# Second-layer feed-forward by seven products: engine and order of the activation pair sums, and the place of the gate's Silu

A Trainium2 kernel in Tile, reviewed for correctness before it was run.

## The reference

~~~python
import jax
import jax.numpy as jnp
from jax import lax
import numpy as np
D_MODEL = 1024
BATCH = 1
SEQ = 512
DEPTH = 2
GRID_W = 64
CTX_LEN = 256
N_MIXERS = 2
N_ATTN_LAYERS = (DEPTH + N_MIXERS - 1) // N_MIXERS
N_RET_LAYERS = DEPTH // N_MIXERS
HEAD_DIM = 64
N_HEADS = D_MODEL // HEAD_DIM
N_KV_HEADS = N_HEADS // 4
GQA_GROUP = N_HEADS // N_KV_HEADS
WINDOW = 128
ATTN_BLOCK = 128
ATTN_PROJ = (N_HEADS + 2 * N_KV_HEADS) * HEAD_DIM
RET_HEADS = D_MODEL // 256
RET_QK_DIM = D_MODEL // RET_HEADS
RET_V_DIM = 2 * D_MODEL // RET_HEADS
RET_VWIDTH = 2 * D_MODEL
RET_CHUNK = 128
RET_PROJ = 2 * D_MODEL + 2 * RET_VWIDTH
D_FF = -(-8 * D_MODEL // (3 * 256)) * 256
ROPE_BASE = 10000.0
EPS = 1e-6
NEG_INF = -1e30
kernel_name = 'hybrid_swa_sink_retention_dit'
def rms_norm(x, g):
    xf = x.astype(jnp.float32)
    y = xf * lax.rsqrt(jnp.mean(xf * xf, axis=-1, keepdims=True) + EPS)
    return (y * g.astype(jnp.float32)).astype(x.dtype)
def modulate(h, shift, scale):
    return h * (1 + scale) + shift
def grid_positions(n):
    rows = n // GRID_W
    row = jnp.broadcast_to(jnp.arange(rows, dtype=jnp.int32)[:, None], (rows, GRID_W)).reshape(n)
    col = jnp.broadcast_to(jnp.arange(GRID_W, dtype=jnp.int32)[None, :], (rows, GRID_W)).reshape(n)
    return row, col
def rope_tables(n, head_dim):
    row, col = grid_positions(n)
    axis_dim = head_dim // 2
    inv = ROPE_BASE ** (-jnp.arange(0, axis_dim, 2, dtype=jnp.float32) / axis_dim)
    ang_r = row.astype(jnp.float32)[:, None] * inv
    ang_c = col.astype(jnp.float32)[:, None] * inv
    return jnp.cos(ang_r), jnp.sin(ang_r), jnp.cos(ang_c), jnp.sin(ang_c)
def rotate_axis(x, cos, sin):
    x1, x2 = jnp.split(x, 2, axis=-1)
    cos = cos[:, None, :]
    sin = sin[:, None, :]
    return jnp.concatenate([x1 * cos - x2 * sin, x1 * sin + x2 * cos], axis=-1)
def rope_2d(x, tables):
    cos_r, sin_r, cos_c, sin_c = tables
    xr, xc = jnp.split(x.astype(jnp.float32), 2, axis=-1)
    out = jnp.concatenate([rotate_axis(xr, cos_r, sin_r), rotate_axis(xc, cos_c, sin_c)], axis=-1)
    return out.astype(x.dtype)
def swiglu(h, w_in, w_out):
    gate, up = jnp.split(h @ w_in, 2, axis=-1)
    return (jax.nn.silu(gate) * up) @ w_out
def windowed_gqa_sink(h_x, h_c, w_qkv, q_gain, k_gain, sink, w_o, need_ctx_out):
    B, S, _ = h_x.shape
    L = h_c.shape[1]
    nb = S // ATTN_BLOCK
    band = ATTN_BLOCK + 2 * WINDOW
    scale = HEAD_DIM ** -0.5
    qd = N_HEADS * HEAD_DIM
    kvd = N_KV_HEADS * HEAD_DIM
    tables = rope_tables(S, HEAD_DIM)
    sink_g = sink.astype(jnp.float32).reshape(N_KV_HEADS, GQA_GROUP)[None, :, :, None, None]
    q_x, k_x, v_x = jnp.split(h_x @ w_qkv, [qd, qd + kvd], axis=-1)
    q_x = rope_2d(rms_norm(q_x.reshape(B, S, N_HEADS, HEAD_DIM), q_gain), tables)
    q_x = q_x.reshape(B, S, N_KV_HEADS, GQA_GROUP, HEAD_DIM)
    k_x = rope_2d(rms_norm(k_x.reshape(B, S, N_KV_HEADS, HEAD_DIM), k_gain), tables)
    v_x = v_x.reshape(B, S, N_KV_HEADS, HEAD_DIM)
    k_c, v_c = jnp.split(h_c @ w_qkv[:, qd:], 2, axis=-1)
    k_c = rms_norm(k_c.reshape(B, L, N_KV_HEADS, HEAD_DIM), k_gain)
    v_c = v_c.reshape(B, L, N_KV_HEADS, HEAD_DIM)
    pad = ((0, 0), (WINDOW, WINDOW), (0, 0), (0, 0))
    k_pad = jnp.pad(k_x, pad)
    v_pad = jnp.pad(v_x, pad)
    r_idx = jnp.arange(ATTN_BLOCK, dtype=jnp.int32)[:, None]
    n_idx = jnp.arange(band, dtype=jnp.int32)[None, :]
    in_window = (n_idx >= r_idx) & (n_idx - r_idx <= 2 * WINDOW)
    def block(b):
        start = b * ATTN_BLOCK
        qb = lax.dynamic_slice_in_dim(q_x, start, ATTN_BLOCK, axis=1)
        kb = lax.dynamic_slice_in_dim(k_pad, start, band, axis=1)
        vb = lax.dynamic_slice_in_dim(v_pad, start, band, axis=1)
        key_pos = start - WINDOW + n_idx
        valid = in_window & (key_pos >= 0) & (key_pos < S)
        s_ctx = jnp.einsum('bqkgd,bnkd->bkgqn', qb, k_c, preferred_element_type=jnp.float32) * scale
        s_loc = jnp.einsum('bqkgd,bnkd->bkgqn', qb, kb, preferred_element_type=jnp.float32) * scale
        s_loc = jnp.where(valid, s_loc, NEG_INF)
        sink_col = jnp.broadcast_to(sink_g, s_ctx.shape[:-1] + (1,))
        p = jax.nn.softmax(jnp.concatenate([s_ctx, s_loc, sink_col], axis=-1), axis=-1).astype(vb.dtype)
        return (jnp.einsum('bkgqn,bnkd->bqkgd', p[..., :L], v_c)
                + jnp.einsum('bkgqn,bnkd->bqkgd', p[..., L:L + band], vb))
    o_x = jnp.moveaxis(lax.map(block, jnp.arange(nb, dtype=jnp.int32)), 0, 1).reshape(B, S, qd)
    out_x = o_x @ w_o
    out_c = None
    if need_ctx_out:
        q_c = rms_norm((h_c @ w_qkv[:, :qd]).reshape(B, L, N_HEADS, HEAD_DIM), q_gain)
        q_c = q_c.reshape(B, L, N_KV_HEADS, GQA_GROUP, HEAD_DIM)
        s_c = jnp.einsum('bqkgd,bnkd->bkgqn', q_c, k_c, preferred_element_type=jnp.float32) * scale
        sink_col = jnp.broadcast_to(sink_g, s_c.shape[:-1] + (1,))
        p_c = jax.nn.softmax(jnp.concatenate([s_c, sink_col], axis=-1), axis=-1).astype(v_c.dtype)
        o_c = jnp.einsum('bkgqn,bnkd->bqkgd', p_c[..., :L], v_c)
        out_c = o_c.reshape(B, L, qd) @ w_o
    return out_c, out_x
def retention_chunked(q, k, v, log_gamma, state0):
    B, T, H, _ = q.shape
    nc = T // RET_CHUNK
    pos = jnp.arange(RET_CHUNK, dtype=jnp.float32)
    diff = pos[:, None] - pos[None, :]
    intra = jnp.where(diff >= 0, jnp.exp(log_gamma[:, None, None] * jnp.maximum(diff, 0.0)), 0.0)
    q_decay = jnp.exp(log_gamma[None, :] * (pos + 1.0)[:, None])[None, :, :, None]
    k_decay = jnp.exp(log_gamma[None, :] * (RET_CHUNK - 1.0 - pos)[:, None])[None, :, :, None]
    chunk_decay = jnp.exp(log_gamma * RET_CHUNK)[None, :, None, None]
    def to_chunks(a):
        return jnp.moveaxis(a.reshape(B, nc, RET_CHUNK, H, a.shape[-1]), 1, 0)
    def step(state, inp):
        qc, kc, vc = inp
        scores = jnp.einsum('bnhd,bmhd->bhnm', qc, kc) * intra
        inner = jnp.einsum('bhnm,bmhe->bnhe', scores, vc)
        cross = jnp.einsum('bnhd,bhde->bnhe', qc, state) * q_decay
        new_state = state * chunk_decay + jnp.einsum('bmhd,bmhe->bhde', kc * k_decay, vc)
        return new_state, inner + cross
    state, out = lax.scan(step, state0, (to_chunks(q), to_chunks(k), to_chunks(v)))
    return jnp.moveaxis(out, 0, 1).reshape(B, T, H, v.shape[-1]), state
def retention_final_state(k, v, log_gamma):
    T = k.shape[1]
    pos = jnp.arange(T, dtype=jnp.float32)
    decay = jnp.exp(log_gamma[None, :] * (T - 1.0 - pos)[:, None])[None, :, :, None]
    return jnp.einsum('bthd,bthe->bhde', k * decay, v)
def bidir_retention(h_x, h_c, w_qkvg, decay_logit, gn_gain, w_o, need_ctx_out):
    B, S, _ = h_x.shape
    L = h_c.shape[1]
    qk = RET_HEADS * RET_QK_DIM
    f32 = jnp.float32
    tables = rope_tables(S, RET_QK_DIM)
    log_g = jax.nn.log_sigmoid(decay_logit.astype(f32))
    k_scale = RET_QK_DIM ** -0.5
    q_x, k_x, v_x, g_x = jnp.split(h_x @ w_qkvg, [qk, 2 * qk, 2 * qk + RET_VWIDTH], axis=-1)
    q_x = rope_2d(q_x.reshape(B, S, RET_HEADS, RET_QK_DIM), tables).astype(f32)
    k_x = rope_2d(k_x.reshape(B, S, RET_HEADS, RET_QK_DIM), tables).astype(f32) * k_scale
    v_x = v_x.reshape(B, S, RET_HEADS, RET_V_DIM).astype(f32)
    k_c, v_c = jnp.split(h_c @ w_qkvg[:, qk:2 * qk + RET_VWIDTH], [qk], axis=-1)
    k_c = k_c.reshape(B, L, RET_HEADS, RET_QK_DIM).astype(f32) * k_scale
    v_c = v_c.reshape(B, L, RET_HEADS, RET_V_DIM).astype(f32)
    def flip(a):
        return jnp.flip(a, axis=1)
    def gated_out(o, g):
        mu = jnp.mean(o, axis=-1, keepdims=True)
        var = jnp.mean(jnp.square(o - mu), axis=-1, keepdims=True)
        y = ((o - mu) * lax.rsqrt(var + EPS)).reshape(o.shape[0], o.shape[1], RET_VWIDTH) * gn_gain.astype(f32)
        return (jax.nn.silu(g) * y.astype(g.dtype)) @ w_o
    out_c = None
    if need_ctx_out:
        q_c = (h_c @ w_qkvg[:, :qk]).reshape(B, L, RET_HEADS, RET_QK_DIM).astype(f32)
        g_c = h_c @ w_qkvg[:, 2 * qk + RET_VWIDTH:]
        zero_state = jnp.zeros((B, RET_HEADS, RET_QK_DIM, RET_V_DIM), f32)
        oc_f, state_f = retention_chunked(q_c, k_c, v_c, log_g[0], zero_state)
        oc_b, state_b = retention_chunked(flip(q_c), flip(k_c), flip(v_c), log_g[1], zero_state)
        out_c = gated_out(oc_f + flip(oc_b), g_c)
    else:
        state_f = retention_final_state(k_c, v_c, log_g[0])
        state_b = retention_final_state(flip(k_c), flip(v_c), log_g[1])
    ox_f, _ = retention_chunked(q_x, k_x, v_x, log_g[0], state_f)
    ox_b, _ = retention_chunked(flip(q_x), flip(k_x), flip(v_x), log_g[1], state_b)
    out_x = gated_out(ox_f + flip(ox_b), g_x)
    return out_c, out_x
def setup_inputs(seed: int = 0) -> dict:
    key = jax.random.key(seed)
    ks = jax.random.split(key, 19)
    f32 = jnp.float32
    def nrm(k, shape, scale):
        return jax.random.normal(k, shape, f32) * scale
    gamma = 1.0 - 2.0 ** (-5.0 - np.arange(RET_HEADS))
    decay_init = jnp.asarray(np.log(gamma / (1.0 - gamma)), dtype=f32)
    return {
        'x': nrm(ks[0], (BATCH, SEQ, D_MODEL), 1.0),
        'c': nrm(ks[1], (BATCH, D_MODEL), 1.0),
        'ctx': nrm(ks[2], (BATCH, CTX_LEN, D_MODEL), 1.0),
        'c_ctx': nrm(ks[3], (D_MODEL,), 1.0),
        'ada_w': nrm(ks[4], (DEPTH, D_MODEL, 6 * D_MODEL), 0.5 * D_MODEL ** -0.5),
        'ada_b': nrm(ks[5], (DEPTH, 6 * D_MODEL), 0.02),
        'norm1_g': 1.0 + nrm(ks[6], (DEPTH, D_MODEL), 0.02),
        'norm2_g': 1.0 + nrm(ks[7], (DEPTH, D_MODEL), 0.02),
        'ffn_w_in': nrm(ks[8], (DEPTH, D_MODEL, 2 * D_FF), D_MODEL ** -0.5),
        'ffn_w_out': nrm(ks[9], (DEPTH, D_FF, D_MODEL), D_FF ** -0.5),
        'attn_w_qkv': nrm(ks[10], (N_ATTN_LAYERS, D_MODEL, ATTN_PROJ), D_MODEL ** -0.5),
        'attn_q_norm': 1.0 + nrm(ks[11], (N_ATTN_LAYERS, HEAD_DIM), 0.02),
        'attn_k_norm': 1.0 + nrm(ks[12], (N_ATTN_LAYERS, HEAD_DIM), 0.02),
        'attn_sink': nrm(ks[13], (N_ATTN_LAYERS, N_HEADS), 0.5),
        'attn_w_o': nrm(ks[14], (N_ATTN_LAYERS, N_HEADS * HEAD_DIM, D_MODEL), (N_HEADS * HEAD_DIM) ** -0.5),
        'ret_w_qkvg': nrm(ks[15], (N_RET_LAYERS, D_MODEL, RET_PROJ), D_MODEL ** -0.5),
        'ret_decay_logit': decay_init[None, None, :] + nrm(ks[16], (N_RET_LAYERS, 2, RET_HEADS), 0.01),
        'ret_gn_g': 1.0 + nrm(ks[17], (N_RET_LAYERS, RET_VWIDTH), 0.02),
        'ret_w_o': nrm(ks[18], (N_RET_LAYERS, RET_VWIDTH, D_MODEL), RET_VWIDTH ** -0.5),
    }
def reference(x, c, ctx, c_ctx, ada_w, ada_b, norm1_g, norm2_g, ffn_w_in, ffn_w_out,
              attn_w_qkv, attn_q_norm, attn_k_norm, attn_sink, attn_w_o,
              ret_w_qkvg, ret_decay_logit, ret_gn_g, ret_w_o):
    c_act = jax.nn.silu(c)[:, None, :]
    cc_act = jax.nn.silu(c_ctx)[None, None, :]
    y_ctx = ctx
    for i in range(DEPTH):
        need_ctx_out = i < DEPTH - 1
        mx = jnp.split(c_act @ ada_w[i] + ada_b[i], 6, axis=-1)
        mc = jnp.split(cc_act @ ada_w[i] + ada_b[i], 6, axis=-1)
        h_x = modulate(rms_norm(x, norm1_g[i]), mx[0], mx[1])
        h_c = modulate(rms_norm(y_ctx, norm1_g[i]), mc[0], mc[1])
        j = i // N_MIXERS
        if i % N_MIXERS == 0:
            out_c, out_x = windowed_gqa_sink(h_x, h_c, attn_w_qkv[j], attn_q_norm[j], attn_k_norm[j],
                                             attn_sink[j], attn_w_o[j], need_ctx_out)
        else:
            out_c, out_x = bidir_retention(h_x, h_c, ret_w_qkvg[j], ret_decay_logit[j], ret_gn_g[j],
                                           ret_w_o[j], need_ctx_out)
        x = x + mx[2] * out_x
        x = x + mx[5] * swiglu(modulate(rms_norm(x, norm2_g[i]), mx[3], mx[4]), ffn_w_in[i], ffn_w_out[i])
        if need_ctx_out:
            y_ctx = y_ctx + mc[2] * out_c
            y_ctx = y_ctx + mc[5] * swiglu(modulate(rms_norm(y_ctx, norm2_g[i]), mc[3], mc[4]),
                                           ffn_w_in[i], ffn_w_out[i])
    return x
_drawn_inputs = setup_inputs
def setup_inputs(seed=0):
    import zlib
    import numpy as np
    out = dict(_drawn_inputs(seed))
    spreads = {}
    factors = {'norm1_g': 7.681,
     'norm2_g': 6.412,
     'attn_q_norm': 8.0,
     'attn_k_norm': 8.0,
     'attn_sink': 8.0,
     'ret_gn_g': 8.0}
    for name, (base, spread) in spreads.items():
        noise = np.random.default_rng([zlib.crc32(name.encode()), seed]).standard_normal(out[name].shape)
        drawn = base * np.exp(spread * noise) if base else spread * noise
        out[name] = jnp.asarray(drawn.astype(out[name].dtype))
    for name, factor in factors.items():
        out[name] = (out[name] * factor).astype(out[name].dtype)
    return out
~~~

## The kernel before

This version gave wrong values:

~~~text
output 0 (1, 512, 1024): relative error 4.898e-01 (under 2e-2 is asked for); farthest at (0, 241, 460): -81.04130554199219 for 39.17317199707031
~~~

Parts that the change does not touch are left out, as marked.

~~~python
import math
from contextlib import ExitStack
import concourse.bass as bass
import concourse.tile as tile
from concourse import mybir
from concourse._compat import with_exitstack
F32 = mybir.dt.float32
F32R = mybir.dt.float32r
BF16 = mybir.dt.bfloat16
AF = mybir.ActivationFunctionType
ALU = mybir.AluOpType
P = 128
D = 1024
KT = D // P
SX = 512
SC = 256
HD = 64
NH = 16
NKV = 4
DFF = 2816
FT = DFF // P
PAIRS = FT // 2
TURN = [p + PAIRS * j for p in range(PAIRS) for j in range(2)]
ROW = 2048
FO_BATCHES = (6, 5)
GU_FIRST, GU_BATCHES = 3, (5, 5, 5, 4)
RH = 4
EPS = 1e-6
UNITS = (4, 5, 8, 6)
WO_ADA = [(0, d) for d in range(8)]
SPLIT_AT = (2, 4)
HALVES = (slice(0, 256), slice(256, 512))
C_ADAB = 0
C_G = C_ADAB + 96
C_QG = C_G + 32
C_KG = C_QG + 1
C_SINK = C_KG + 1
C_DEC = C_SINK + 16
C_GN = C_DEC + 8
C_EPS = C_GN + 16
C_C = C_EPS + 1
N_SMALL = C_C + 16
NM = 7
PRB = 9
TTB = 8
@with_exitstack
def dit_kernel(ctx, tc, xT, cT, crow, small, consts, masks, tabs0, tabs1, jtab, adaQ, adaN, adaT, wst, wgu, wfo, wgu1, wfo1, out):
    nc = tc.nc
    mult, add, sub = ALU.mult, ALU.add, ALU.subtract
    PSUM = bass.MemoryType.PSUM
    NTOK = (SX, SC)
    grid = ctx.enter_context(tc.tile_pool(name="grid", bufs=1, side="right"))
    nc.vector.memset(grid.tile([P, 56], F32, name="off_grid"), 0.0)
    cp = ctx.enter_context(tc.tile_pool(name="cp", bufs=1, reuse_waits="tile"))
    rp = ctx.enter_context(tc.tile_pool(name="rp", bufs=1, reuse_waits="tile"))
    psJ = ctx.enter_context(tc.tile_pool(name="psJ", bufs=1, reuse_waits="tile", space=PSUM))
    def T(pool, cols, tag, bufs, dt=F32):
        return pool.tile([P, cols], dt, tag=tag, bufs=bufs, name=tag)
    def pj(n=512):
        return T(psJ, 512, "pj", 2)[:, :n]
    sm_t = cp.tile([P, N_SMALL], F32, name="small_sb")
    cst = cp.tile([P, 256], F32, name="const_sb")
    nc.sync.dma_start(sm_t, small)
    ident, bd = cst[:, 0:128], cst[:, 128:256]
    ones = cp.tile([P, P], F32, name="ones_sb")
    nc.gpsimd.memset(ones, 1.0)
    eps = sm_t[:, C_EPS:C_EPS + 1]
    mods = {(l, s): cp.tile([P, 6, 8], F32, name=f"mod{l}{s}") for l in range(2) for s in range(2)}
    acol = {(l, s, w): cp.tile([P, 8], F32, name=f"acol{l}{s}{w}")
            for l, s, w in ((0, 0, 0), (0, 1, 0), (0, 0, 1), (0, 1, 1), (1, 0, 0), (1, 1, 0), (1, 0, 1))}
    gm2 = cp.tile([P, 32], F32, name="gm2")
    nc.vector.tensor_scalar(gm2, sm_t[:, C_G:C_G + 32], -2.0, None, op0=mult)
    qk_gain = cp.tile([P, 2], F32, name="qk_gain")
    nc.vector.tensor_scalar(qk_gain[:, 0:1], sm_t[:, C_QG:C_QG + 1], -0.25, None, op0=mult)
    nc.vector.tensor_scalar(qk_gain[:, 1:2], sm_t[:, C_KG:C_KG + 1], -2.0, None, op0=mult)
    nsink = cp.tile([P, NH], F32, name="nsink")
    nc.vector.tensor_scalar(nsink, sm_t[:, C_SINK:C_SINK + NH], -1.0, None, op0=mult)
    order = mybir.DependencyInfo(mybir.DependencyClass.NoSync, mybir.DependencyReason.DATA)
    turn = {"pre": None, "lnexp": [], "silu": []}
    by_hand = [False]
    def after(ins, others):
        for o in others if not by_hand[0] else ():
            tc.add_manual_dep(ins.ins, o.ins.name, order, reason="table set turn")
    def ln_exp_turn():
        pre = nc.scalar.preload_act_table_set("natural_log_exp_and_others")
        after(pre, turn["silu"])
        turn.update(pre=pre, lnexp=[], silu=[])
    def lnexp(*args, **kw):
        ins = nc.scalar.activation(*args, **kw)
        after(ins, [turn["pre"]])
        turn["lnexp"].append(ins)
        return ins
    def silu(out_, in_):
        ins = nc.scalar.activation(out_, in_, AF.Silu)
        after(ins, turn["silu"][:1] or turn["lnexp"])
        turn["silu"].append(ins)
    def fold_gain(l, s, which, d0=0, d1=8):
        g0 = (2 * l + which) * 8
# ... lines 99 to 185 left out
    def off_grid(pool, cols):
        nc.gpsimd.memset(T(pool, cols, "off%d" % cols, 1), 0.0)
    def h_tiles(s):
        hi = t_h(s)
# ... lines 190 to 209 left out
    def cond_rows(pool):
        cr = T(pool, 2048, "crow", 1)
        nc.sync.dma_start(cr, crow.broadcast_to([P, 2048]))
        for i in range(2):
            silu(cr[:, i * 1024:(i + 1) * 1024], cr[:, i * 1024:(i + 1) * 1024])
        return cr
    def ada_load(l, part, d, room, eng=nc.sync):
# ... lines 217 to 229 left out
    A = ExitStack()
    psA = A.enter_context(tc.tile_pool(name="psA", bufs=1, reuse_waits="tile", space=PSUM))
    hpool[0] = A.enter_context(tc.tile_pool(name="hA", bufs=1, reuse_waits="tile", side="right"))
# ... lines 233 to 238 left out
    def cond_silu(t):
        silu(t[:, :, 0:2], sm_t[:, C_C:C_C + 16].rearrange("p (k s) -> p k s", s=2))
    res0 = [load_stream(0, (nc.sync, nc.scalar)), None]
    nc.sync.dma_start(cst, consts)
# ... lines 243 to 297 left out
    AK = ExitStack()
    akv = AK.enter_context(tc.tile_pool(name="akv", bufs=1, reuse_waits="tile"))
    psS = ExitStack()
    ps_v = psS.enter_context(tc.tile_pool(name="psS", bufs=1, reuse_waits="tile", space=PSUM))
    St = ExitStack()
    st_p = St.enter_context(tc.tile_pool(name="st", bufs=1, reuse_waits="tile"))
# ... lines 304 to 468 left out
    ap = At.enter_context(tc.tile_pool(name="ap", bufs=1, reuse_waits="tile"))
# ... lines 470 to 569 left out
    psA2 = At.enter_context(tc.tile_pool(name="psA2", bufs=1, reuse_waits="tile", space=PSUM))
# ... lines 571 to 574 left out
    class Block:
# ... lines 576 to 582 left out
        def score(self, i):
# ... lines 584 to 591 left out
            top = stats[hd][:, 1, c + hd % 2:c + hd % 2 + 1]
            nc.gpsimd.tensor_copy(pt[:, n:n + 1], top)
            lo, x0 = st[:, i % 2:i % 2 + 1], self.lk[0] * P if nl else 0
            if nl == 384:
# ... lines 596 to 638 left out
        def output(self):
# ... lines 640 to 642 left out
            for i, r in enumerate(self.factors if self.plain else ()):
                e, c = i % 2, slice(i // 2 * P, i // 2 * P + P)
                ins = nc.tensor.matmul(factor[64 * e:64 * e + 64, c], r.broadcast_to([P, 64]), ident, start=True, stop=True)
                tc.add_manual_dep(ins.ins, self.last.ins.name, run_dep, reason="value products in one run")
# ... lines 647 to 649 left out
            for ki, (t, tt) in enumerate(zip(self.keys, self.tt)):
                vg = vt[t][:, g * HD:(g + 1) * HD]
                f, l = ki == 0, ki == len(self.keys) - 1
                for e in range(2):
                    ins = nc.tensor.matmul(O[64 * e:64 * e + 64, :], vg, tt[:, 256 * e:256 * e + 256], start=f, stop=l)
                    if f:
                        tc.add_manual_dep(ins.ins, self.last.ins.name, run_dep, reason="value products in one run")
            if self.plain and g == NKV - 1:
                nc.vector.tensor_tensor(scaled[:, 256:512], O, scaled[:, 0:256], op=mult)
                O = scaled[:, 256:512]
# ... lines 660 to 671 left out
            O = O.rearrange("p (e q) -> p e q", e=2)
# ... lines 673 to 695 left out
    dp = ctx.enter_context(tc.tile_pool(name="dp", bufs=1, space=bass.MemoryType.DRAM))
    flat = lambda t: t.rearrange("a p n -> (a p n)").rearrange("(x y) -> x y", y=2048)
    fo_sum = [dp.tile([4, n, P, 512], F32, name=f"fo_sum{b}") for b, n in enumerate(FO_BATCHES)]
    def sum_copy(dst, src, behind):
        after(nc.sync.dma_start(flat(dst), flat(src), max_dma_last_dim=ROW), [behind] if behind else [])
    def sum_add(dst, src, behind):
        after(nc.gpsimd.dma_start(flat(dst), flat(src), accum_op=add, max_dma_last_dim=ROW), [behind] if behind else [])
    def fo_steps(b):
        rows = slice(sum(FO_BATCHES[:b]), sum(FO_BATCHES[:b + 1]))
# ... lines 705 to 722 left out
    lg = cp.tile([P, 8], F32, name="lg")
    t1 = cp.tile([P, 8], F32, name="lg_t1")
    t2 = cp.tile([P, 8], F32, name="lg_t2")
    t3 = cp.tile([P, 8], F32, name="lg_t3")
# ... lines 727 to 732 left out
    NTERM = 10
# ... lines 734 to 739 left out
    dcol = cp.tile([P, 4, RH], F32, name="dcol")
# ... lines 741 to 757 left out
    PARTS_AT = {(2, 4): 2, (2, 5): 3, (3, 0): 3, (3, 1): 2, (3, 2): 2, (3, 3): 2, (3, 4): 2, (3, 5): 2}
# ... lines 759 to 783 left out
    PLAIN = 2
    WIDE = SX + SC
    THIRDS = (slice(0, 384), slice(384, WIDE))
    E = ExitStack()
    ep = E.enter_context(tc.tile_pool(name="ep", bufs=1, reuse_waits="tile"))
    wo_p = A.enter_context(tc.tile_pool(name="wo", bufs=1, reuse_waits="tile"))
# ... lines 790 to 826 left out
    F = ExitStack()
    psF = F.enter_context(tc.tile_pool(name="psF", bufs=1, reuse_waits="tile", space=PSUM))
    Q = ExitStack()
    hq = Q.enter_context(tc.tile_pool(name="hq", bufs=1, reuse_waits="tile", side="right"))
    fp = F.enter_context(tc.tile_pool(name="fp", bufs=1, reuse_waits="tile"))
# ... lines 832 to 836 left out
    A = {(k, 0): parts(T(ep, 768, "aq", 8, F32R)) for k in range(KT)}
    A.update({(k, 1): parts(quarter()) for k in range(KT)})
    def latent_shape():
        h1 = THIRDS[0]
        for k in range(KT):
            t, b, (hi, lo) = tm[k], mods[0, 0][:, 3, k:k + 1], A[k, 0]
            nc.vector.scalar_tensor_tensor(t[:, 0:SX], xr[k], acol[0, 0, 1][:, k:k + 1], ssq[0], mult, mult)
            ins = nc.scalar.activation(hi, t[:, h1], AF.Identity, bias=b)
            end = nc.vector.scalar_tensor_tensor(lo, t[:, h1], b, hi, add, sub)
        return ins, end
    context_shifts = []
# ... lines 848 to 861 left out
    def token_sums():
        h1, h2 = THIRDS
        for k in range(4):
            t1, t2 = tm[k], tm[k + 4]
            for j in (k, k + 4):
                nc.scalar.activation(tm[j][:, h1], tm[j][:, h1], AF.Identity, bias=mods[0, 0][:, 3, j:j + 1])
            nc.vector.tensor_tensor(t2[:, h2], t1[:, h2], t2[:, h2], op=sub)
            nc.vector.tensor_tensor(t1[:, h2], t1[:, h1], t1[:, h2], op=sub)
            nc.vector.tensor_tensor(t1[:, h1], t2[:, h2], t1[:, h1], op=sub)
            nc.vector.tensor_tensor(park[:, k * 384:(k + 1) * 384], t2[:, h1], t1[:, h1], op=add)
            for n, t in ((1, t2[:, h2]), (3, t1[:, h2]), (2, t1[:, h1])):
                S[n, k] = parts(quarter())
                split(t, *S[n, k])
# ... lines 875 to 878 left out
    S = {}
    operand = {"11": lambda k: A[k, 0], "12": lambda k: A[k + 4, 0], "22": lambda k: A[k + 4, 1],
               **{n: (lambda k, n=n: S[n, k]) for n in (1, 2, 3, 4)}}
    pairs, saved = [], [dp.tile([7, 2, P, 384], F32, name=f"saved{m}") for m in range(PAIRS // 2 + 1)]
# ... lines 883 to 888 left out
    def pair_sums():
        k = len(pairs) - 1
        a, b = pairs[-1]
        h1, h2 = THIRDS
        c, d = op_t(), op_t()
        nc.vector.tensor_tensor(b[:, h1], b[:, h1], b[:, h2], op=sub)
        nc.vector.tensor_tensor(c[:, h1], b[:, h1], a[:, h1], op=sub)
        nc.vector.scalar_tensor_tensor(d[:, h1], c[:, h1], -1.0, b[:, h2], mult, sub)
        end = nc.vector.tensor_tensor(c[:, h2], a[:, h2], c[:, h1], op=add)
        for i, t in enumerate((a, b, c)):
            nc.gpsimd.dma_start(saved[k // 2][2 * i:2 * i + 2, k % 2].rearrange("a p n -> p a n"),
                                t.rearrange("p (a n) -> p a n", a=2))
        nc.gpsimd.dma_start(saved[k // 2][6, k % 2], d[:, h1])
        return end
    def project_half(w, i, tag):
# ... lines 904 to 906 left out
    def gate_half(w, i):
        t = t_hn(384)
        silu(t, project_half(w, i, "X"))
        return t
    def plain(w, ts=()):
# ... lines 912 to 916 left out
    def first_two(w, w1):
        a, ts = new_act(0), []
        for i in range(2):
            X, Y = bank("X"), bank("Y")
            project_pair(w, [A[k, i] for k in range(KT)], (X, Y), None if i else context_shape)
            t = t_sq(384)
            silu(t, X)
            finish_half(a, i, t, Y)
            if i == 0:
                for shift in context_shifts:
                    after(shift, turn["silu"][-1:])
                ts.append(gate_half(w1[0], 0))
        plain(w1, ts)
# ... lines 930 to 942 left out
    def ada_ahead():
        if ada_q:
            ada_w.append(ada_load(*ada_q[0][:3], fp, nc.gpsimd if len(fo) else nc.sync))
    L_, R_ = slice(0, 512), slice(512, 1024)
    tile = {}
# ... lines 948 to 950 left out
    def load_up(pos):
        u = tile[pos]["u"] = raw_turn()
        nc.sync.dma_start(u[:, R_], wgu[3, pos])
        nc.sync.dma_start(u[:, L_], wgu[2, pos])
        nc.gpsimd.dma_start(u[:, L_], wgu[3, pos], accum_op=add)
    def load_sum(pos):
        t = tile[pos]["t"] = T(fp, 512, "t1raw", 1)
        nc.sync.dma_start(t, wgu[0, pos])
        nc.gpsimd.dma_start(t, wgu[2, pos], accum_op=add)
    def split_gate(pos):
        t = tile[pos]
# ... lines 962 to 969 left out
    def last_gate(pos):
        t = tile[pos]
        silu(t["c21"], t["Y"])
        finish_half(t["a"], 1, t["c21"], t["c22"])
        if pos % 2:
            pair_sums()
    def seven(pos, jobs):
        t = tile[pos]
        X, Y, Z = bank("X"), bank("Y"), bank("Z")
# ... lines 979 to 984 left out
        load_up(pos + 1) if pos + 1 < FT else fo_load(1)
        c11, c12 = t_hn(384), t_hn(384)
        nc.scalar.copy(c11, Y)
        product(X, operand["12"], t["b11"], 512, True)
        b3 = w_parts(fp, 1)
        split(t["u"], *b3)
        load_gate(pos + 2) if pos + 2 < FT else fo_load(2 * (pos + 2 - FT))
        nc.vector.tensor_tensor(c11, c11, X, op=add)
        product(Y, operand[2], b24, 0, False)
        jobs[0]()
        nc.scalar.copy(c12, Y)
        silu(c11, c11)
        if pos + 1 < FT:
            split_gate(pos + 1)
# ... lines 999 to 1013 left out
        t["a"] = new_act(pos % 2)
        end = finish_half(t["a"], 0, c11, c12)
        jobs[2]()
        return end
# ... lines 1018 to 1023 left out
    FO = [(prod, m) for prod in range(7) for m in range((PAIRS + 1) // 2)]
    FO_TOKENS, FO_WEIGHTS = (0, 1, 4, 2, 6, 5, 3), (0, 1, 4, 7, 6, 3, 5)
# ... lines 1026 to 1205 left out
    def rows_silu():
        for i in range(2):
            silu(row_t[0][:, i * 1024:(i + 1) * 1024], row_t[0][:, i * 1024:(i + 1) * 1024])
    def gates_negated():
        ends.pop(0)()
# ... lines 1211 to 1216 left out
    def add_chunk(raw, i):
        nc.gpsimd.dma_start(raw, wst[i], accum_op=add)
    def split_chunk(raw, behind=()):
        w = w_parts(hpool[0])
# ... lines 1221 to 1228 left out
    with tc.manual_schedule(engines=Hand):
# ... lines 1230 to 1251 left out
        for i, (prod, m) in enumerate(FO):
# ... lines 1253 to 1275 left out
            if i == 2:
                Q.close()
                H = ExitStack()
                hpool[0] = H.enter_context(tc.tile_pool(name="hR", bufs=1, reuse_waits="tile", side="right"))
# ... lines 1280 to 1291 left out
    R = ExitStack()
    hS = H.enter_context(tc.tile_pool(name="hS", bufs=1, reuse_waits="tile", side="right"))
    psR = R.enter_context(tc.tile_pool(name="psR", bufs=1, reuse_waits="tile", space=PSUM))
    qw = R.enter_context(tc.tile_pool(name="qw", bufs=1, reuse_waits="tile"))
    qa = R.enter_context(tc.tile_pool(name="qa", bufs=1, reuse_waits="tile"))
    qp = R.enter_context(tc.tile_pool(name="qp", bufs=1, reuse_waits="tile"))
# ... lines 1298 to 1395 left out
    def values_first(w, between=None):
        Y = [W4("Z"), W4("Z")]
# ... lines 1398 to 1411 left out
    gu_sum = [dp.tile([2, n, P, 512], F32, name=f"gu_sum{b}") for b, n in enumerate(GU_BATCHES)]
    fo_sum1 = [dp.tile([4, 3, P, 1024], F32, name=f"fo_sum1{b}") for b in range(2)]
# ... lines 1414 to 1426 left out
    PLACES = (("s", 2), ("s", 4), ("o", 0), ("o", 2), ("o", 1), ("o", 3), ("o", 4), ("o", 6))
# ... lines 1428 to 1449 left out
    for hd in range(RH):
# ... lines 1451 to 1630 left out
            nc.vector.bn_stats(bst, ov[n])
            nc.vector.bn_aggr(mv[:, 2 * n:2 * n + 2], bst)
        lnexp(r, var, AF.Ln, bias=eps)
        lnexp(r, r, AF.Exp, scale=-0.5)
        nc.vector.tensor_tensor(z, r, r, op=mult)
        nc.vector.scalar_tensor_tensor(z, var, EPS, z, add, mult)
        nc.vector.tensor_scalar(z, z, -0.5, 1.5, op0=mult, op1=add)
        nc.vector.tensor_tensor(r, r, z, op=mult)
        for n in (2, 3, 0, 1):
            raw = ov[n]
            if last and n == 1:
                ov[n] = t_hn(512)
            nc.vector.tensor_scalar(ov[n], raw, mv[:, 2 * n:2 * n + 1], r[:, n:n + 1], op0=sub, op1=mult)
        if not last:
            dx, dcx = strips(hd + 1)
        def gated(n):
            silu(gate[n], gate[n])
            nc.vector.tensor_tensor(gate[n], ov[n], gate[n], op=mult)
        tps, turns = [], []
        yt = [(t_qk(), t_qk()) for _ in range(4)]
        def transposes(i):
            if not tps:
                tps.extend((W4("X"), W4("X"), W4("Y"), W4("Y")))
            for n in (2 * i, 2 * i + 1):
                for e in range(4):
                    nc.tensor.transpose(tps[e][:, n * P:(n + 1) * P], gate[n][:, e * P:(e + 1) * P], ident)
        def turned(c):
            for e, (hi, lo) in enumerate(yt):
                gn = sm_t[:, C_GN + hd * 4 + e:C_GN + hd * 4 + e + 1]
                turns.append(nc.scalar.activation(hi[:, c], tps[e][:, c], AF.Identity, scale=gn))
                nc.vector.scalar_tensor_tensor(lo[:, c], tps[e][:, c], gn, hi[:, c], mult, sub)
        gated(2)
        gated(3)
        if last:
            transposes(1)
            turned(HALVES[1])
        product_v(Zg, quarter_of(4), w22, False, (1,))
        for t in range(2):
            ins = nc.vector.tensor_tensor(gate[t], Zg[t], gate[t], op=sub)
            now(hd, "g", t, ins)
            gated(t)
        if not last:
            b11, Yv, vt = values_first(first_weights_v(hd + 1))
            transposes(1)
            transposes(0)
            turned(slice(0, SX))
            cv = context_values(b11)
        wpos[0] = chunk_base + 16 * hd + 12
        w = []
        def out_tile(d, c, tags="XY"):
            while len(w) * 2 <= d:
                w.append(next_w(hpool[0]))
            oo = (W4(tags[d % 2]) if tags[d % 2] != "j" else pj())[:, c]
            for k in range(4):
                c0 = k * 256 + (d % 2) * P
                mm3(oo, [p[c0 // 512][:, c0 % 512:c0 % 512 + P] if type(p) is list else p[:, c0:c0 + P]
                         for p in w[d // 2]],
                    (yt[k][0][:, c], yt[k][1][:, c]), k == 0, k == 3)
            return nc.vector.scalar_tensor_tensor(xr[d][:, c], oo, mods[1, 0][:, 2, d:d + 1], xr[d][:, c], mult, add)
        if hd < RH - 1:
            for d in range(KT):
                now(hd, "o", d, out_tile(d, slice(0, SX)))
            continue
        for i in range(4):
            if i < 2:
                raw = w_raw()
                w.append([[T(qp, 512, "hc", 8, F32R) for _ in range(2)] for _ in range(2)])
                for j in range(2):
                    split(raw[:, j * 512:(j + 1) * 512], w[i][0][j], w[i][1][j])
            else:
                w.append((T(rp, 1024, "whi", 2, F32R), T(rp, 1024, "wlo", 2, F32R)))
                split(w_raw(), *w[i], turns[3:4])
        H.close()
        hM, hW, hX = (ctx.enter_context(tc.tile_pool(name=n, bufs=1, reuse_waits="tile", side="right"))
                      for n in ("hM", "hW", "hX"))
        ahead = []
        def first_weights(room, behind=()):
            raw = w_raw()
            hi, lo = room()
            ahead.append((hi, lo))
            after(nc.scalar.copy(hi, raw), behind)
            return nc.vector.tensor_tensor(lo, raw, hi, op=sub)
        wx_parts = lambda: (T(qw, 1024, "wx", 4, F32R), T(qw, 1024, "wx", 4, F32R))
        hW_parts = lambda: (T(hW, 1024, "whi", 2, F32R), T(hW, 1024, "wlo", 2, F32R))
        hm = [T(hM, 512, "hm", 8) for _ in range(KT)]
        hx = [(T(hX, 512, "hx0", 2, F32R), T(hX, 512, "hx0", 2, F32R))]
        off_grid(hX, 48)
        hx += [(T(hX, 512, "hx", 14, F32R), T(hX, 512, "hx", 14, F32R)) for _ in range(KT - 1)]
        off_grid(hX, 16)
        done = []
        def second_norm(k, c, behind=()):
            return modulate(1, 0, 1, k, xr, hx[k], c, hm[k][:, c], behind)
        ln_exp_turn()
        for i, c in ((0, HALVES[1]), (1, HALVES[0])):
            for d in range(KT):
                ins = out_tile(d, c, "XY" if i else "jZ")
                add_square(0, d, xr[d], c, eng=(nc.vector, nc.gpsimd)[i], fresh=i == 0)
                if (i, d) == (0, 3):
                    transposes(0)
                    turned(HALVES[0])
                    after(turn["pre"], turns[7:8])
                if (i, d) in ((0, 5), (0, 7)):
                    first_weights(wx_parts)
                if (i, d) == (1, 1):
                    rms(0, HALVES[1])
                if i == 1 and d > 1:
                    done.append(second_norm(d - 2, HALVES[1], [ins]))
                if i == 1 and d > 3:
                    after(ins, done[d - 4:d - 3])
        done += [second_norm(k, HALVES[1]) for k in (KT - 2, KT - 1)]
        for i in (5, 7):
            weights_end = first_weights(hW_parts, done[i:i + 1])
            after(weights_end, done[-1:])
    norm_end, half_end = [], []
    def second_half(behind):
        norm_end.append(rms(0, HALVES[0], behind=behind))
        for k in range(KT):
            half_end[:] = [second_norm(k, HALVES[0])]
    R.close()
    F = ExitStack()
    psF = F.enter_context(tc.tile_pool(name="psF", bufs=1, reuse_waits="tile", space=PSUM))
    fa = F.enter_context(tc.tile_pool(name="fa", bufs=1, reuse_waits="tile"))
    fp = F.enter_context(tc.tile_pool(name="fp", bufs=1, reuse_waits="tile"))
    ring += [rp, rp, hW, hW]
    wsel[0] = 0
    sh2 = T(fp, 48, "sh2", 1)
    sA = [(T(fp, 512, "sA", 16, F32R), T(fp, 512, "sA", 16, F32R)) for _ in range(KT)]
    off_grid(fp, 16)
    operand_a = operands(lambda k, half: [a[:, HALVES[half]] for a in hx[k]], sA)
    bank = lambda n: T(psF, 512, n, 2)[:, 0:SC]
    ax = lambda: T(fa, 512, "ax", 8)
    h1, h2 = HALVES
    kept, pairs, tile = [], [], {}
    saved1 = [dp.tile([6, P, 2, SC], F32, name=f"saved1{m}") for m in range(PAIRS // 2 + 1)]
    def new_act(j):
        if j:
            pairs[-1] += [ax(), ax()]
            return [pairs[-1][2][:, c] for c in HALVES]
        if len(pairs) % 2 == 0:
            kept.append(T(fp, 512, "kept", 6))
        pairs.append([kept[-1][:, HALVES[len(pairs) % 2]], ax()])
        return [pairs[-1][0], pairs[-1][1][:, h2]]
    def pair_sums():
        k = len(pairs) - 1
        a, d, b, c = pairs[-1]
        nc.vector.tensor_tensor(b[:, h1], b[:, h1], b[:, h2], op=sub)
        nc.vector.tensor_tensor(c[:, h1], b[:, h1], a, op=sub)
        nc.vector.scalar_tensor_tensor(d[:, h1], c[:, h1], -1.0, b[:, h2], mult, sub)
        nc.vector.tensor_tensor(c[:, h2], d[:, h2], c[:, h1], op=add)
        for i, t in enumerate((b, c, d)):
            nc.gpsimd.dma_start(saved1[k // 2][2 * i:2 * i + 2, :, k % 2].rearrange("a p n -> p a n"),
                                t.rearrange("p (a n) -> p a n", a=2))
    def half(i):
        return [(a[:, HALVES[i]], b[:, HALVES[i]]) for a, b in hx]
    def finish(go, uo, j):
        a, t = new_act(j), t_hn(SX)
        silu(t, go)
        for i, c in enumerate(HALVES):
            ins = nc.vector.tensor_tensor(a[i], t[:, c], uo[:, c], op=mult)
        if j:
            pair_sums()
        return ins
    def first_two():
        banks = [(T(psF, 512, "X", 2), T(psF, 512, "Y", 2)) for _ in range(2)]
        for i in (1, 0):
            c = HALVES[i]
            for f, (go, uo) in enumerate(banks):
                project_pair(ahead[2 * f:2 * f + 2], half(i), (go[:, c], uo[:, c]), second_half if i > f else None, 5)
        return [finish(*b, j) for j, b in enumerate(banks)]
    def plain(w):
        go, uo = T(psF, 512, "X", 2), T(psF, 512, "Y", 2)
        for i, c in enumerate(HALVES):
            project(w[0], half(i), go[:, c])
            project(w[1], half(i), uo[:, c])
        return finish(go, uo, 0)
    def gu_rows(i, pos):
        for b, n in enumerate(GU_BATCHES):
            p0 = GU_FIRST + sum(GU_BATCHES[:b])
            if p0 <= pos < p0 + n:
                return gu_sum[b][i, pos - p0]
    def load_gate(pos):
        t = tile[pos] = {"g": T(rp, 1024, "wraw", 2) if pos > GU_FIRST else T(fp, 1024, "wraw", 3)}
        nc.sync.dma_start(two(t["g"]), rows_of(wgu1[0:2, pos]))
    def load_up(pos):
        u = tile[pos]["u"] = T(fp, 1024, "wraw", 3)
        nc.sync.dma_start(u[:, R_], wgu1[3, pos])
        nc.sync.dma_start(u[:, L_], gu_rows(1, pos))
    def load_sum(pos):
        t = tile[pos]["t"] = T(fp, 512, "t1raw", 2)
        nc.sync.dma_start(t, gu_rows(0, pos))
    def split_gate(pos):
        t = tile[pos]
        t["b11"] = w_parts(fp)
        split(t["g"], *t["b11"])
    def second_sum(pos):
        t = tile[pos]
        nc.vector.tensor_tensor(t["g"][:, L_], t["t"], t["u"][:, R_], op=add)
    def split_sum(pos):
        t = tile[pos]
        t["w1"] = T(hM, 512, "hm", 8, F32R), T(hM, 512, "hm", 8, F32R)
        split(t["t"], *t["w1"])
        nc.vector.tensor_tensor(t["g"][:, R_], t["g"][:, R_], t["g"][:, L_], op=add)
    def split_sums(pos):
        t = tile[pos]
        t["b24"] = w_parts(fp)
        split(t["g"], *t["b24"])
    def last_gate(pos):
        t = tile.pop(pos)
        silu(t["c21"], t["Y"])
        nc.vector.tensor_tensor(t["a"][1], t["c21"], t["c22"], op=mult)
        if pos % 2:
            pair_sums()
    def seven(pos):
        t, more = tile[pos], pos + 1 < FT
        X, Y, Z = bank("X"), bank("Y"), bank("Z")
        t["Y"] = Y
        product(Y, operand_a("11"), t["b11"], 0, True)
        if pos > GU_FIRST:
            last_gate(pos - 1)
        b3 = w_parts(fp)
        split(t["u"], *b3)
        if pos + 2 < FT:
            load_gate(pos + 2)
            load_sum(pos + 2)
            load_up(pos + 2)
        else:
            for i in ((0, 1), (2, 3, 4))[pos + 2 - FT]:
                fo_load(i)
        c11, c12 = t_hn(SC), t_hn(SC)
        nc.scalar.copy(c11, Y)
        product(X, operand_a("12"), t["b11"], 512, True)
        nc.vector.tensor_tensor(c11, c11, X, op=add)
        split_gate(pos + 1) if more else fo_split(0)
        silu(c11, c11)
        product(Y, operand_a(2), t["b24"], 0, False)
        if more:
            second_sum(pos + 1)
        nc.scalar.copy(c12, Y)
        product(Z, operand_a(1), t["w1"], 0, True)
        if more:
            split_sum(pos + 1)
        c22, t["c21"] = t_sq(SC), t_sq(SC)
        t["c22"] = c22
        nc.scalar.copy(t["c21"], Z)
        product(Y, operand_a(3), b3, 0, False)
        nc.scalar.copy(c22, Y)
        product(Z, operand_a(4), b3, 512, False)
        nc.vector.tensor_tensor(c22, t["c21"], c22, op=sub)
        product(Y, operand_a("22"), t["b24"], 512, False)
        nc.vector.tensor_tensor(c12, Z, c12, op=sub)
        t["a"] = new_act(pos % 2)
        nc.vector.tensor_tensor(t["a"][0], c11, c12, op=mult)
        split_sums(pos + 1) if more else fo_split(1)
    FO1_TOKENS, FO1_ROOMS = (None, 5, 2, 0, 4, 3, 1), (rp, fp, rp, fp, fp)
    def fo_load(i):
        if i >= len(FO):
            return
        prod, m = FO[i]
        n = min(2, PAIRS - 2 * m)
        room, kind = FO1_ROOMS[i % 5], FO_WEIGHTS[prod]
        w = T(room, 1024, "wraw", 2 if room is rp else 3)
        src = wfo1[kind, m] if kind < 4 else fo_sum1[m // 3][kind - 4, m % 3]
        nc.sync.dma_start(w[:, 0:512 * n], src[:, 0:512 * n])
        x = ax() if prod else kept[m]
        if prod:
            nc.sync.dma_start(x[:, 0:SC * n].rearrange("p (a n) -> p a n", a=n),
                              saved1[m][FO1_TOKENS[prod]][:, 0:n])
        fo[i] = [x[:, 0:SC * n], w[:, 0:512 * n]]
    def fo_split(i):
        x, w = fo[i]
        ws, xs = [t[:, 0:w.shape[1]] for t in w_parts(fp)], [T(hX, 512, "hx", 14, F32R)[:, 0:x.shape[1]] for _ in range(2)]
        split(w, *ws)
        split(x, *xs)
        fo[i] = [xs, ws]
    def fo_step(i, o, first, joined=False):
        parts_, k = [], 2 * FO[i][1]
        for j in (i, i + 1) if joined else (i,):
            x, w = fo.pop(j)
            for n in range(x[0].shape[1] // SC):
                parts_.append((k, [t[:, HALVES[n]] for t in x], w, n * 512))
                k += 1
        def one(k, xs, w, c, d):
            ws = slice(c + d * P, c + (d + 1) * P)
            for e, (p, r) in enumerate(((w[0], xs[0]), (w[1], xs[0]), (w[0], xs[1]))):
                nc.tensor.matmul(o[d], p[:, ws], r, start=first and k + e == 0,
                                 stop=k == PAIRS - 1 and e == 2, skip_group_check=True)
        if joined:
            for d in range(4):
                for part in parts_:
                    one(*part, d)
        else:
            for part in parts_:
                for d in range(4):
                    one(*part, d)
    def fo_add(o, d0, half, minus=False, store=None):
        for d in range(d0, d0 + 4):
            t = xr[d][:, HALVES[half]]
            g = mods[1, 0][:, 0 if minus else 5, d:d + 1]
            nc.vector.scalar_tensor_tensor(t, o[d - d0], g, t, mult, add)
            if store:
                store.dma_start(out[:, d, HALVES[half]], t)
    first_two()
    nc.vector.tensor_scalar(mods[1, 0][:, 0], mods[1, 0][:, 5], -1.0, None, op0=mult)
    w = [next_w(fp, behind=norm_end, late=half_end) for _ in range(2)]
    load_gate(3)
    load_up(3)
    load_sum(3)
    load_gate(4)
    load_sum(4)
    load_up(4)
    token_sums(hm, 3, sh2, sA, [weights_end], (sub, add))
    other_parts()
    third = plain(w)
    for st in (fo1[0][6], fo1[1][6], fo1[0][7], fo1[1][7]):
        st(half_end[0])
    split_gate(3)
    second_sum(3)
    split_sum(3)
    split_sums(3)
    fo.clear()
    with tc.manual_schedule(engines=Hand):
        by_hand[0] = True
        for pos in range(GU_FIRST, FT):
            seven(pos)
        o = fo_y = [bank("Y"), bank("Z"), bank("Z"), bank("Y")]
        for i, (prod, m) in enumerate(FO):
            if m == 0 and prod:
                o = fo_y if prod in (2, 4) else fo_z if prod == 5 else [bank("X"), bank("X"), pj(SC), pj(SC)] \
                    if prod in (1, 3) else [bank("Y"), bank("Z"), bank("Z"), bank("Y")]
                if prod == 3:
                    fo_z = o
            if i == 0:
                last_gate(FT - 1)
            joined = i == len(FO) - 2
            if not joined:
                fo_split(i + 2)
                fo_load(i + 5)
            fo_step(i, o, prod in (0, 1, 3, 6), joined)
            if m == (PAIRS - 1) // 2:
                for args in (((0, 0),), ((0, 0, False, nc.gpsimd),), ((4, 0, True),), ((4, 1),),
                             ((4, 1, True, nc.gpsimd), (0, 1)), ((4, 0, False, nc.gpsimd),), ())[prod]:
                    fo_add(o, *args)
            if joined:
                break
        fo_add(o, 0, 1, False, nc.sync)
        by_hand[0] = False
    F.close()
def _cols(w, n0, n):
    return w[:, n0:n0 + n].reshape(KT, P, n).transpose(1, 0, 2).reshape(P, KT * n)
def _weight_stream(np, qkv, wo0, ffn_in, qkvg, wo1):
    ch = []
    for j in range(2):
        ch.append(_cols(qkv, 1024 + 128 * j, 128))
    wv = qkv[:, 1280:1536].reshape(KT, P, 256).transpose(1, 0, 2)
    ch += [wv[:, 0:4].reshape(P, 1024), wv[:, 4:8].reshape(P, 1024)]
    def q_tile(j):
        ch.append(_cols(qkv, 128 * j, 128))
    q_tile(0)
    q_tile(1)
    for i in range(24):
        if i < 18 and i % 6 in (1, 3):
            q_tile(2 * (i // 6) + 2 + i % 6 // 3)
    for d in range(KT):
        ch.append(_cols(wo0, 128 * d, 128))
    perm = np.concatenate([np.arange(0, 64), np.arange(128, 192), np.arange(64, 128), np.arange(192, 256)])
    for hd in range(RH):
        k = qkvg[:, 1024 + 256 * hd:1280 + 256 * hd][:, perm].reshape(2, 4, P, 256).transpose(0, 2, 1, 3)
        q = qkvg[:, 256 * hd:256 * hd + 256][:, perm].reshape(2, 4, P, 256).transpose(0, 2, 1, 3)
        ch += [k[0].reshape(P, 1024), k[1].reshape(P, 1024), q[0].reshape(P, 1024), q[1].reshape(P, 1024)]
        for base in (2048, 4096):
            v = qkvg[:, base + 512 * hd:base + 512 * hd + 512].reshape(4, 2, P, 512).transpose(0, 2, 1, 3)
            ch += [v[i].reshape(P, 1024) for i in range(4)]
        rows = wo1[512 * hd:512 * hd + 512].reshape(4, P, D).transpose(1, 0, 2)
        for i in range(4):
            ch.append(rows[:, :, 256 * i:256 * i + 256].reshape(P, 1024))
    for f in TURN[:3]:
        ch += [_cols(ffn_in[1], 128 * f, 128), _cols(ffn_in[1], DFF + 128 * f, 128)]
    return np.ascontiguousarray(np.stack(ch))
def _quarters(np, w_in, w_out):
    gate, up = (w_in[:, i * DFF:(i + 1) * DFF].reshape(2, 4, P, FT, P).transpose(0, 3, 2, 1, 4).reshape(2, FT, P, 512)
                for i in range(2))
    wgu = np.ascontiguousarray(np.concatenate([gate, up])[:, TURN])
    wfo = w_out.reshape(2, PAIRS, P, 2, 512).transpose(3, 0, 1, 2, 4).reshape(4, PAIRS, P, 512)
    return wgu, np.ascontiguousarray(wfo)
def _angles(np, head_dim):
    ax = head_dim // 2
    inv = (np.float32(10000.0) ** (-np.arange(0, ax, 2, dtype=np.float32) / np.float32(ax))).astype(np.float32)
    pos = np.arange(SX)
    ar = ((pos // 64).astype(np.float32)[:, None] * inv).astype(np.float64)
    ac = ((pos % 64).astype(np.float32)[:, None] * inv).astype(np.float64)
# ... lines 2021 to 2078 left out
def kernel(**inputs):
# ... lines 2080 to 2085 left out
    for name, a in arrs.items():
        arrays[f"in_{name}_dram"] = a
        args.append(nc.dram_tensor(f"in_{name}_dram", a.shape, mybir.dt.from_np(a.dtype),
                                   kind="ExternalInput").ap())
    args.append(nc.dram_tensor("out_0_dram", (P, KT, SX), F32, kind="ExternalOutput").ap())
# ... lines 2091 to 2096 left out
~~~

## The change

The change takes load off VectorE in the hand-scheduled feed-forward of the second layer. The four sums of each activation pair, which feed the seven-product output multiplication, move to GpSimd. The difference of the first two blocks is now taken directly, before its input is overwritten. The Silu of the first gate half is issued after the PSUM copy of `c21`, so ScalarE frees PSUM banks earlier and TensorE waits less.

~~~diff
--- before.py
+++ after.py
@@ -1772,12 +1772,12 @@
         return [pairs[-1][0], pairs[-1][1][:, h2]]
     def pair_sums():
         k = len(pairs) - 1
         a, d, b, c = pairs[-1]
-        nc.vector.tensor_tensor(b[:, h1], b[:, h1], b[:, h2], op=sub)
-        nc.vector.tensor_tensor(c[:, h1], b[:, h1], a, op=sub)
-        nc.vector.scalar_tensor_tensor(d[:, h1], c[:, h1], -1.0, b[:, h2], mult, sub)
-        nc.vector.tensor_tensor(c[:, h2], d[:, h2], c[:, h1], op=add)
+        nc.gpsimd.tensor_tensor(d[:, h1], a, b[:, h1], op=sub)
+        nc.gpsimd.tensor_tensor(b[:, h1], b[:, h1], b[:, h2], op=sub)
+        nc.gpsimd.tensor_tensor(c[:, h1], b[:, h1], a, op=sub)
+        nc.gpsimd.tensor_tensor(c[:, h2], d[:, h2], c[:, h1], op=add)
         for i, t in enumerate((b, c, d)):
             nc.gpsimd.dma_start(saved1[k // 2][2 * i:2 * i + 2, :, k % 2].rearrange("a p n -> p a n"),
                                 t.rearrange("p (a n) -> p a n", a=2))
     def half(i):
@@ -1860,9 +1860,8 @@
         nc.scalar.copy(c11, Y)
         product(X, operand_a("12"), t["b11"], 512, True)
         nc.vector.tensor_tensor(c11, c11, X, op=add)
         split_gate(pos + 1) if more else fo_split(0)
-        silu(c11, c11)
         product(Y, operand_a(2), t["b24"], 0, False)
         if more:
             second_sum(pos + 1)
         nc.scalar.copy(c12, Y)
@@ -1871,8 +1870,9 @@
             split_sum(pos + 1)
         c22, t["c21"] = t_sq(SC), t_sq(SC)
         t["c22"] = c22
         nc.scalar.copy(t["c21"], Z)
+        silu(c11, c11)
         product(Y, operand_a(3), b3, 0, False)
         nc.scalar.copy(c22, Y)
         product(Z, operand_a(4), b3, 512, False)
         nc.vector.tensor_tensor(c22, t["c21"], c22, op=sub)
~~~

## The check

The check is the build for the chip, then a run in the instruction-level simulator with its race detector on. The run must end, and the outputs must be finite and agree with the reference within bounds. The ways it can end:

A. it passes
B. a data race: two accesses to the same memory (SBUF, PSUM or DRAM) that nothing orders, a PSUM bank conflict among them
C. a semaphore race: a wait that different increments can meet, or an increment or clear that is not ordered with a wait and can change what the wait sees
D. deadlock or hang: instructions wait on each other for ever, whether the build finds the cycle, the simulator stops, or the run times out
E. NaN or inf turns up in an output or on the way
F. wrong values: finite, but they differ from the reference by more than the check allows
G. a read of memory that was never written or still holds another tile's data, or an access out of bounds
H. the build refuses the kernel: no space, an operand or instruction that the hardware rules do not allow, or a check of the builder such as low-precision accumulation
I. the chip stops the program with an error

## The review, before the run

**Moved sums, algebra.** The old code gives `b1 = b1-b2`, `c1 = b1-b2-a`, `d1 = -c1-b2 = a-b1` (original `b1`) and `c2 = d2+c1`. The new code computes `d1 = a-b1` first, then the same `b1`, `c1` and `c2`. Only the rounding of `d1` differs. The values match the version that missed by 4.898e-01, so this hunk cannot repair that error.

**Moved sums, ordering.**
- `d[:, h1]` reads `b[:, h1]` before the in-place subtraction, in code order on one engine.
- The Trainium skill's "GPSIMD Engine Reference" warns that consecutive Pool instructions are no barrier between Q7 cores. Here each core rereads only its own partitions.
- The three stores follow on the same tiles, so the tracked dependencies give them their waits.
- - All operands are fp32 in SBUF (`kept` from `fp` and `ax` from `fa`), so GpSimd may touch them.

**Slots.** `ax` has 8 buffers and each pair takes 3. From pair 3 on, a pair's first tile reuses a slot freed by an earlier pair's store. `c` is still first written after `b`. `kept` needs 6 tiles for 11 pairs and has 6. No new cycle appears.

**Moved Silu.** `c11` is finished by the `X` add on VectorE and next read by `nc.vector.tensor_tensor(t["a"][0], c11, c12, op=mult)`. The Silu still lies between the two. `c12`, `c21` and `c22` do not depend on it, and the first-write order of `t_hn` and `t_sq` is unchanged. The Y and Z copies keep their order against the products.

**Least trusted place: which block is which in the output product.** Let X[j,t] be feature half j (`TURN` puts j = pos % 2) and token half t.

In `seven`, `"a"[0] = c11*c12` is token half 0 and `"a"[1] = c21*c22` is token half 1. `finish` fills the same way through `HALVES`.

`new_act(0)` returns `[pairs[-1][0], pairs[-1][1][:, h2]]`. With `a, d, b, c = pairs[-1]` this gives a = X[0,t0] and d2 = X[0,t1]. `new_act(1)` gives b1 = X[1,t0] and b2 = X[1,t1].

Now the consumer. Stores go in the order `(b, c, d)`, so index 5 is d2. `FO1_TOKENS = (None, 5, 2, 0, 4, 3, 1)` makes product 1 use d2. `FO_WEIGHTS[1] = 1` is output half 0, feature half 1, by the transpose in `_quarters`. Products 0 and 1 are the only ones added by `(0, 0)`, and the output is stored after product 1.

Output half 0 for token half 0 must be W[0]·X[0,t0] + W[1]·X[1,t0]. The code multiplies W[1] by X[0,t1]: the wrong feature half and the wrong tokens.

The remaining combinations confirm the intended layout. Writing B[j][t] for X[j,t], they are a correct Winograd scheme when d2 = B21 = X[1,t0] and b1 = B12 = X[0,t1]. Then b1-b2, c1, d1 and c2 are the negatives of the usual T3, T2, T1 and T4. The additive weight sums and negated gates in `fo_add` fit.

So `new_act` and `pair_sums` disagree: the off-diagonal blocks are exchanged. The earlier worst element (token 241, column 460) lies in output half 0, token half 0, exactly this block. The diff touches neither `new_act`, nor the token table, nor the roles of `b1` and `d2`. The same exchange remains.

**Other checks.**
- The DRAM shapes of `saved1` agree between store and load, including n = 1 for m = 5.
- `mods[1, 0][:, 0]` is overwritten only after the last `second_norm` use visible here, which reads other columns.
- Nothing new creates NaN: `d[:, h1]` and both halves of `c` are written before storing.
- Lines left out could hold another fault, but the change does not reach them.

Chances: A 2%, B 2%, C 1%, D 2%, E 0.5%, F 90%, G 1%, H 1%, I 0.5%.

Forecast: F

## The result

The version gave wrong values.

~~~text
output 0 (1, 512, 1024): relative error 4.898e-01 (under 2e-2 is asked for); farthest at (0, 241, 460): -81.04130554199219 for 39.17317199707031
~~~

## The repair

A later version passed the same check. Against the failing version:

~~~diff
--- before.py
+++ after.py
@@ -1758,27 +1758,27 @@
     off_grid(fp, 16)
     operand_a = operands(lambda k, half: [a[:, HALVES[half]] for a in hx[k]], sA)
     bank = lambda n: T(psF, 512, n, 2)[:, 0:SC]
     ax = lambda: T(fa, 512, "ax", 8)
     h1, h2 = HALVES
     kept, pairs, tile = [], [], {}
     saved1 = [dp.tile([6, P, 2, SC], F32, name=f"saved1{m}") for m in range(PAIRS // 2 + 1)]
     def new_act(j):
         if j:
-            pairs[-1] += [ax(), ax()]
-            return [pairs[-1][2][:, c] for c in HALVES]
+            return [t[:, h2] for t in pairs[-1][1:]]
         if len(pairs) % 2 == 0:
             kept.append(T(fp, 512, "kept", 6))
-        pairs.append([kept[-1][:, HALVES[len(pairs) % 2]], ax()])
-        return [pairs[-1][0], pairs[-1][1][:, h2]]
+        pairs.append((kept[-1][:, HALVES[len(pairs) % 2]], ax(), ax()))
+        return [pairs[-1][0], pairs[-1][2][:, h1]]
     def pair_sums():
         k = len(pairs) - 1
-        a, d, b, c = pairs[-1]
+        a, d, b = pairs[-1]
+        c = ax()
         nc.gpsimd.tensor_tensor(d[:, h1], a, b[:, h1], op=sub)
         nc.gpsimd.tensor_tensor(b[:, h1], b[:, h1], b[:, h2], op=sub)
         nc.gpsimd.tensor_tensor(c[:, h1], b[:, h1], a, op=sub)
         nc.gpsimd.tensor_tensor(c[:, h2], d[:, h2], c[:, h1], op=add)
         for i, t in enumerate((b, c, d)):
             nc.gpsimd.dma_start(saved1[k // 2][2 * i:2 * i + 2, :, k % 2].rearrange("a p n -> p a n"),
                                 t.rearrange("p (a n) -> p a n", a=2))
     def half(i):
         return [(a[:, HALVES[i]], b[:, HALVES[i]]) for a, b in hx]
~~~

## Why

The fault is in `new_act`, which the change leaves alone. It exchanges the two off-diagonal blocks of each pair of activation tiles.

Write X[j,t] for the activations of feature half j and token half t. `TURN` alternates the feature halves, so j is `pos % 2`. `finish` fills element i of `new_act(j)` from `HALVES[i]`. In `seven` and `last_gate`, element 0 gets `c11` times `c12` and element 1 gets `c21` times `c22`. So the index into the returned list is the token half in both.

With `a, d, b, c = pairs[-1]`, the failing version returns these places:

- Even turn, `return [pairs[-1][0], pairs[-1][1][:, h2]]`: a = X[0,t0] and d2 = X[0,t1].
- Odd turn, `return [pairs[-1][2][:, c] for c in HALVES]`: b1 = X[1,t0] and b2 = X[1,t1].

The reader expects d2 and b1 the other way round. `pair_sums` stores `(b, c, d)` in two halves each, so d2 has index 5 in `saved1`. `FO1_TOKENS = (None, 5, 2, 0, 4, 3, 1)` gives index 5 to product 1. `FO_WEIGHTS` gives that product kind 1, which by the transpose in `_quarters` is output half 0, feature half 1.

Of the seven argument lists for `fo_add`, only those of products 0 and 1 touch features 0 to 511 of tokens 0 to 255. That block should therefore be W[0]·X[0,t0] + W[1]·X[1,t0]. The failing version adds W[1]·X[0,t1] instead.

The reported element (0, 241, 460) lies in that block. Of the pair's blocks and sums it takes only a and d2. The changed sums do not write these, and the moved Silu of `c11` gives the same value later. This explains why -81.04130554199219 is printed to the last digit both before and after the change. If the weight sums are right, which the passing run supports, the exchange replaces one of the two terms in every output block. An overall relative error of 4.898e-01 is in keeping with that, though the figure itself was not derived.

In the repair, the returned places cure the fault:

- `return [pairs[-1][0], pairs[-1][2][:, h1]]` puts X[0,t1] in b1.
- `return [t[:, h2] for t in pairs[-1][1:]]` puts X[1,t0] in d2 and X[1,t1] in b2.

The four sums then form B11-B12, B12-B22, B12-B22-B11 and B21+B12-B22-B11. These are the negatives of Winograd's token sums, and a, b2 and d2 are the plain blocks.

Making `b` already in the even turn is needed, because its first half is now written there. Making `c` inside `pair_sums` and using a tuple in place of a list only follow from this. A pair still takes three `ax` tiles, and `c` was already first written in `pair_sums`.

The repair changes values and does not quiet a check. The four GpSimd sums stay as they are in it, and the moved `silu(c11, c11)` is not in its diff. Both belong to the version that passed, so neither caused the failure.

The lines that fill `fo_sum1` and the bodies of `product` and `operands` are left out. That they agree with this layout rests on the passing run.

## On a chip

A chip should return wrong values from the same exchange without any error: the check reported nothing but the values, and the code only computes from the wrong block. This rests on the code, in `new_act`, `FO1_TOKENS` and `_quarters`; no chip run is shown.

## The review in hindsight

The review was right in both letter and cause. The step that decided it was to give each returned place of `new_act` a pair of feature half and token half, and then to follow index 5 of `saved1` through `FO1_TOKENS` and `FO_WEIGHTS` to an output block. "The code multiplies W[1] by X[0,t1]" is exactly what the repair corrects. The layout it named as intended, "d2 = B21 = X[1,t0] and b1 = B12 = X[0,t1]", is the layout of the repair.

Expanding the old and the new sums also helped. It showed that the first hunk preserves the algebra, so that hunk could not repair the earlier error of 4.898e-01. Placing the reported element in a block made only from a and d2 tied that error to the exchange.

One side remark claims more than the printed lines show. It says that `second_norm` "reads other columns" of `mods[1, 0]`, but the body of the kernel's own `modulate` is not printed. Nothing in the result turned on it.

## What to carry to other kernels

When a change only moves or reorders work that already gave wrong values, expand the old and the new formulas symbolically. If they agree, still check the ordering that the move creates, and look for the earlier fault in code that the change does not touch. In a block scheme such as Winograd's, label every stored block with its feature half and token half at the producer, then follow one output block through the store order, the index tables and the weight layout. The farthest element of the failure report selects the block to follow first.
